# A change to a kernel

A Trainium2 kernel in raw Bass. Each change is traced through the code before it is run; then its result is given, and at the end why.

## The inputs

From the reference program:

~~~python
D_MODEL = 1024
BATCH = 1
SEQ = 256
DEPTH = 2
CHUNK = 64
MEM_LEN = 256
Q_BLOCK = 128
N_MIXERS = 2
DA_HEADS = 6
DA_HEAD_DIM = 64
DA_WIDTH = DA_HEADS * 2 * DA_HEAD_DIM
HG_HEADS = 6
HG_KEY_DIM = 128
HG_VAL_DIM = 128
HG_KEY_WIDTH = HG_HEADS * HG_KEY_DIM
HG_VAL_WIDTH = HG_HEADS * HG_VAL_DIM
MEM_HEADS = 4
MEM_HEAD_DIM = 64
MEM_WIDTH = MEM_HEADS * MEM_HEAD_DIM
MIX_WIDTH = DA_WIDTH + MEM_WIDTH
D_FF_DENSE = 2816
N_EXPERTS = 8
TOP_K = 2
D_FF_EXPERT = 3584
EPS = 1e-6
MASK_VALUE = -1e30
N_A = (DEPTH + 1) // 2
N_B = DEPTH // 2
F32 = jnp.float32
DEPTH_2 = 1
D_MIX = D_MODEL
GLA_HEADS = 4
GLA_DV = (D_MIX // 2) // GLA_HEADS
GLA_DK = GLA_DV // 2
GLA_GATE_RANK = 16
GLA_TAU = 16.0
GLA_CHUNK = 64
MOBA_HEADS = 8
MOBA_HD = (D_MIX - GLA_HEADS * GLA_DV) // MOBA_HEADS
MOBA_BLOCK = 256
MOBA_TOPK = 3
MOBA_QCHUNK = 8
REL_BUCKETS = 32
REL_MAX_DIST = 128
D_FF = 4 * D_MODEL
N_ADA = 6
GLA_QK_W = GLA_HEADS * GLA_DK
GLA_V_W = GLA_HEADS * GLA_DV
D_IN = sum(IN_WIDTHS)
def setup_inputs(seed=0):
    out = dict(first_inputs(seed))
    for name, value in second_inputs(seed + 1).items():
        if name != "x":
            out[name + "_2"] = value
    return out
def setup_inputs(seed=0):
    import zlib
    import numpy as np
    out = dict(_drawn_inputs(seed))
    spreads = {}
    factors = {'a_lam_k1': 3.059,
     'a_lam_q2': 3.217,
     'a_subln': 6.119,
     'a_mem_norm': 8.0,
     'b_norm_mix': 4.196,
     'b_out_norm': 8.0,
     'b_mem_norm': 8.0,
     'dense_norm': 4.298,
     'b_gla_gate_2': 3.188,
     'g_gla_out_2': 3.45,
     'moe_norm': 8.0}
    for name, (base, spread) in spreads.items():
        noise = np.random.default_rng([zlib.crc32(name.encode()), seed]).standard_normal(out[name].shape)
        drawn = base * np.exp(spread * noise) if base else spread * noise
        out[name] = __import__('jax').numpy.asarray(drawn.astype(out[name].dtype))
    for name, factor in factors.items():
        out[name] = (out[name] * factor).astype(out[name].dtype)
    return out
~~~

## The kernel

This version passes the check below. Parts that the changes do not touch are left out, as marked.

~~~python
from contextlib import ExitStack
import numpy as np
import concourse.bass as bass
from concourse import mybir
F32 = mybir.dt.float32
F32R = mybir.dt.float32r
BF16 = mybir.dt.bfloat16
I32 = mybir.dt.int32
U32 = mybir.dt.uint32
ALU = mybir.AluOpType
ACT = mybir.ActivationFunctionType
AX = mybir.AxisListType
P = 128
SEQ = 256
TILES = SEQ // P
D = 1024
KC = D // P
EPS = 1e-6
MASKED = -1e30
DA_HEADS = 6
DA_W = DA_HEADS * P
CHUNK = 64
LAM_INIT = 0.8 - 0.6 * float(np.exp(0.0))
MEM_PAIRS = 2
HG_HEADS = 6
HG_W = HG_HEADS * P
FF_DENSE = 2816
EXPERTS = 8
# ... lines 29 to 33 left out
GLA_RANK = 16
GLA_TAU = 16.0
MOBA_PAIRS = 4
BUCKETS = 32
MAX_DIST = 128
FF2 = 4096
# ... lines 40 to 45 stand in the diff
HID = 256
DENSE_STEPS = FF_DENSE // HID
EHID = 512
# ... lines 49 to 51 left out
C_IDENT, C_LATER, C_IOTA, C_TREE = 0, P, 2 * P, 3 * P
C_DIST = C_TREE + 8 * P
C_MASK = C_DIST + TILES * SEQ
C_BEFORE = C_MASK + TILES * SEQ
C_ALL = C_BEFORE + EXPERTS * EXPERTS
# ... lines 57 to 60 left out
def constants():
# ... lines 62 to 66 left out
    c[:, C_TREE:C_TREE + P] = np.eye(P)
    for level in range(7):
        s, t = a[:, None] >> level, a[None, :] >> level
# ... lines 70 to 77 stand in the diff
    exact = BUCKETS // 2
    ratio = np.maximum(n, 1).astype(np.float32) / exact
    large = exact + (np.log(ratio) / np.float32(np.log(MAX_DIST / exact)) * (BUCKETS - exact)).astype(np.int32)
    bucket = np.where(n < exact, n, np.minimum(large, BUCKETS - 1))
# ... lines 82 to 85 left out
class Signals:
    def __init__(self, who, semaphore, numbers):
        self.who, self.semaphore, self.numbers = who, semaphore, numbers
        self.name, self.sem, self.n = None, None, 0
    def stage(self, name):
        self.name = f"{self.who}_{name}"
        self.sem, self.n = self.semaphore(self.name), 0
# ... lines 93 to 98 left out
    def also(self, *label):
        self.numbers[label] = (self.name, self.n)
    def last(self):
        return self.sem, self.n
def program(nc, A, consts, buckets, out, semaphores, numbers, known, stages, capacity):
    ctx = ExitStack()
    def sb(name, shape, dt=F32, stack=ctx):
        return stack.enter_context(nc.sbuf_tensor(name, shape, dt))
    def semaphore(name):
# ... lines 108 to 110 left out
    def at(*label):
        if known is None:
            return semaphore("prep_dry"), 1
        name, n = known[label]
        return semaphore(name), n
    with ctx:
# ... lines 117 to 120 left out
        gain = sb("gain", [P, 2, D])
# ... lines 122 to 126 left out
        con = sb("con", [P, C_ALL])
        mix = sb("mix", [P, TILES, D])
        kv = sb("kv", [P, 2, TILES, 512])
        zero = sb("zero", [P, P], BF16)
        ones = sb("ones", [P, P])
        c_col = sb("c_col", [P, KC])
        one_row = sb("one_row", [P, 4 * N_ADA - 1])
        sumsq = sb("sumsq", [P, TILES])
# ... lines 135 to 147 stand in the diff
        proj = sb("proj", [P, TILES, 3584], F32, over)
        work = sb("work", [P, 9728], F32, over)
        over.close()
# ... lines 151 to 163 left out
        rows = sb("rows", [P, 2, D], F32, over)
# ... lines 165 to 193 left out
        bank = [ctx.enter_context(nc.psum_tensor(f"bank{i}", [P, 512], F32)) for i in range(8)]
# ... lines 195 to 197 left out
        rel_rows = nc.dram_tensor("rel_rows", (2 * MOBA_PAIRS, 2 * SEQ), F32, kind="Internal").ap()
# ... lines 199 to 205 left out
        B = {}
        b = 0
        for name, blocks in (("kv_a", 1), ("kv_b", 1), ("a_in", 5), ("a_out", 2), ("b_in", 7), ("b_out", 2),
                             ("in_2", 7), ("out_2", 2)):
            B[name] = b
            b += blocks
        class Ring:
            def __init__(self, name, first=0, credit=0):
                self.first, self.credit = first, credit
                self.landed = [semaphore(f"{name}landed{i}") for i in range(RING)]
                self.hi = semaphore(f"{name}hi_ready")
                self.lo = semaphore(f"{name}lo_ready")
                self.hi_used = semaphore(f"{name}unit_hi_used")
                self.used = semaphore(f"{name}unit_used")
        ring = Ring("")
        more_ring = Ring("more_", G["experts"], RING)
        block_out = semaphore("block_out")
        gain_in = [semaphore("gain_in0"), semaphore("gain_in1")]
        loaded = {n: semaphore(f"in_{n}") for n in
                  ("con", "ident", "x", "mem", "lam", "rel", "lb", "router", "c", "wgate", "bgate", "bias0", "bias1")}
        rel_stored = semaphore("rel_stored")
        h_stored = semaphore("h_stored")
        h_back = semaphore("h_back")
        y_cleared = semaphore("y_cleared")
# ... lines 230 to 236 left out
        def have(name):
            return name in stages
# ... lines 239 to 265 left out
        def part(buf, start, *dims):
            n = int(np.prod(dims))
            names = "abc"[:len(dims)]
            pattern = "p (" + " ".join(names) + ") -> p " + " ".join(names)
            return buf[:, start:start + n].rearrange(pattern, **dict(zip(names, dims)))
        class Pairs:
            def __init__(self, tag, n, qT, kT, q_cols, k_cols, probs, probsT, v, dv, first):
# ... lines 273 to 288 stand in the diff
                         [proj[:, t, q0 + i * P:q0 + (i + 1) * P] for i in range(MEM_PAIRS) for t in range(TILES)],
                         [kvl[:, t, i * P:(i + 1) * P] for i in range(MEM_PAIRS) for t in range(TILES)],
# ... lines 291 to 297 stand in the diff
                     [proj2[:, t, M0 + i * P:M0 + (i + 1) * P] for i in range(MOBA_PAIRS) for t in range(TILES)],
                     [proj2[:, t, M0 + 512 + i * P:M0 + 512 + (i + 1) * P] for i in range(MOBA_PAIRS) for t in range(TILES)],
                     [proj2[:, k, 0:1024].rearrange("p (m t s) -> p m t s", m=2, t=TILES) for k in range(2)],
                     [proj2[:, k, M0:M0 + 1024].rearrange("p (m t s) -> p m t s", m=2, t=TILES) for k in range(2)],
                     lambda i, m, t: proj2[:, t, M0 + 1024 + (2 * i + m) * 64:M0 + 1024 + (2 * i + m + 1) * 64], 64, 512)
        class Decayed:
            def __init__(self, tag, groups, per, place, keys, v, widths):
                self.tag, self.groups, self.per = tag, groups, per
                self.heads = groups * per
                n = groups * SEQ
                self.q, self.k, self.after, self.before = (part(place, i * n, groups, SEQ) for i in range(4))
                self.per_bank = 8 // per
                self.att = part(place, 4 * n, self.heads * TILES, P)
                self.cross = part(place, 4 * n + self.heads * TILES * P, self.heads, P)
                self.dq = [z[:, 0:n // 2].rearrange("p (g s) -> p g s", g=groups)
                           for z in (mix[:, :, :].rearrange("p t d -> p (t d)"), plain[:, 1])]
                self.dk = [z[:, 0:n].rearrange("p (g s) -> p g s", g=groups) for z in (keys, plain[:, 0])]
                self.v = v
                self.widths = widths
                if per == 1:
                    self.outs = [(h, t) for h in range(self.heads) for t in range(TILES)]
                else:
                    self.outs = [(per * g + hh, t) for hh in range(per) for g in range(groups) for t in range(TILES)]
# ... lines 321 to 342 left out
        taken = [taken_a, taken_b]
        pick = taken_a
        h_again = rows[:, :, :]
        def y_place(e, again):
            return y_dram.rearrange("(e two p) d -> p e two d", two=2, p=P)[:, bass.ds(e, 1), again, :].rearrange("p e d -> p (e d)")
# ... lines 348 to 350 left out
            def __init__(self, name):
                self.gated = semaphore(f"{name}_gated")
                self.hidden = semaphore(f"{name}_hidden")
                self.turned = semaphore(f"{name}_hidden_turned")
                self.hid_hi = semaphore(f"{name}_hidden_hi")
                self.hid_lo = semaphore(f"{name}_hidden_lo")
        class ExpertLoop(Loop):
            def __init__(self, name):
                super().__init__(name)
                self.picked = semaphore(f"{name}_picked")
                self.named = semaphore(f"{name}_tokens_named")
                self.listed = semaphore(f"{name}_tokens_listed")
                self.rows_in = [semaphore(f"{name}_rows_in{i}") for i in range(2)]
                self.rows_turned = semaphore(f"{name}_rows_turned")
                self.slots_hi = semaphore(f"{name}_slots_hi")
                self.slots_lo = semaphore(f"{name}_slots_lo")
                self.y_out = semaphore(f"{name}_y_out")
                self.y_stored = semaphore(f"{name}_y_stored")
                self.y_free = semaphore(f"{name}_y_free")
# ... lines 370 to 403 left out
                pool.tensor_tensor(o, a, b, ALU.mult).then_inc(S(tag, "keys", level), 1)
# ... lines 405 to 523 left out
        def _(pool):
# ... lines 525 to 552 left out
            for n, name in enumerate(("a_lam_q1", "a_lam_q2", "a_lam_k1", "a_lam_k2")):
                pool.dma_start(lam4[:, n, :], A[name][0].partition_broadcast(P)).then_inc(loaded["lam"], 16)
            pool.dma_start(lb[:, 0, :], A["b_lb_logits"].rearrange("l (h p) -> p (l h)", p=P),
                           allow_slow_non_contiguous=True).then_inc(loaded["lb"], 16)
            pool.dma_start(b_gate[:, :], A["b_gla_gate_2"].rearrange("l (g p) -> p (l g)", p=P),
                           allow_slow_non_contiguous=True).then_inc(loaded["bgate"], 16)
            pool.dma_start(c_col[:, :], A["c_2"].rearrange("b (k p) -> p (b k)", p=P),
                           allow_slow_non_contiguous=True).then_inc(loaded["c"], 16)
            pool.dma_start(con[:, P:C_ALL], consts[:, P:C_ALL]).then_inc(loaded["con"], 16)
            pool.wait_ge(*at("rel rows"))
            pool.dma_start(rel_rows, relout).then_inc(rel_stored, 16)
# ... lines 564 to 574 stand in the diff
                load_gain()
            if have("hgrn"):
                if have("ada"):
# ... lines 578 to 580 left out
            if have("route"):
                pool.wait_ge(*at("b_out", "added", 1))
                pool.dma_start(w_router[:, :, :], A["moe_router"].rearrange("l (k p) e -> p (l k) e", p=P)).then_inc(loaded["router"], 16)
# ... lines 584 to 589 left out
            if have("experts"):
# ... lines 591 to 598 left out
                def store(e):
                    pool.wait_ge(L.y_out, e + 2)
                    pool.dma_start(y_place(e, 0), y_rows[:, e % 2, :]).then_inc(L.y_stored, 16)
# ... lines 602 to 607 stand in the diff
                load_ada(pool, ada_first[:, :, :], 0)
                for e in range(EXPERTS):
                    if e + 3 < EXPERTS:
# ... lines 611 to 613 left out
                pool.wait_ge(*at("experts run"))
# ... lines 615 to 652 left out
        def flat(ap):
            return ap.rearrange("p a b -> p (a b)")
        NORM_BLOCKS = [(kc, t) for kc in range(KC) for t in range(TILES)]
        @block.scalar
        def _(act):
# ... lines 658 to 673 left out
            def norm(tag, src, junk, *waits):
# ... lines 675 to 678 left out
                for t in range(1 if halves(tag) else TILES):
                    if t == 0 or isinstance(tiles, list):
                        act.wait_ge(*(tiles[t] if isinstance(tiles, list) else tiles))
                    sq = act.activation(junk[:, t, 0:D], src[:, t, :], ACT.Square, accum_out=sumsq[:, t:t + 1])
# ... lines 683 to 685 left out
            def turn_split(tag, unit):
                act.wait_ge(ring.used, unit) if unit else None
                for n in range(4):
                    act.wait_ge(*at(tag, "turned", n))
                    act.activation(flat(hT_hi[:, 2 * n:2 * n + 2, :]), bank[6 + n % 2][:, :], ACT.Copy)\
                       .then_inc(S(tag, "hi", n), 1)
            def turn_copy(tag, dst, cols, scale=1.0):
                for n in range(0, cols, 512):
                    act.wait_ge(*at(tag, "turned", n // 512))
                    act.activation(dst[:, n:n + 512], bank[6 + n // 512 % 2][:, 0:min(512, cols - n)], ACT.Copy, scale=scale)\
                       .then_inc(S(tag, "taken", n // 512), 1)
# ... lines 697 to 703 stand in the diff
                    for t in range(TILES):
                        out_ = act.activation(dst[:, t, c:c + n], bank[2 * ((B[name] + j) % 3) + t][:, 0:n], ACT.Copy)
                    out_.then_inc(block_out, 1)
                for j, (c, n) in enumerate(COLS[name]):
                    for h in range(2 if j or name == "kv_a" else 0):
# ... lines 709 to 718 stand in the diff
                if before is not None:
                    head_norm(before)
                def exponentials(i):
                    k = i % 2
                    act.wait_ge(*at(a.tag, "max", i))
                    for m in range(2):
                        for t in range(TILES):
                            j = 2 * m + t
                            e = act.activation(a.probs[k][:, m, t, :], a.probs[k][:, m, t, :], ACT.Exp,
                                               bias=top[:, k, j:j + 1], accum_out=sums[:, i % 4, j:j + 1])
                    e.then_inc(S(a.tag, "exp", i), 1)
# ... lines 730 to 740 left out
            def head_norm(tag):
                act.wait_ge(*at(tag, "head variance"))
                act.activation(headsq[:, :], headsq[:, :], ACT.Sqrt).then_inc(S(tag, "head deviation"), 1)
# ... lines 744 to 780 left out
            def prepare():
# ... lines 782 to 786 left out
                act.activation(rel_places()[2], bank[0][0:8, :], ACT.Copy).then_inc(S("rel rows"), 1)
            if have("memory"):
# ... lines 789 to 791 left out
                product("kv_a", kv[:, 0], lambda: (norm("norm_a", x, mix, (loaded["x"], 16), at("norm_kv_b", "h")), begin("kv_b")))
                turn_split("norm_kv_b", G["kv_b"])
                product("kv_b", kv[:, 1], lambda: begin("a_in"))
            if have("a_in"):
# ... lines 796 to 809 stand in the diff
                act.activation(c_col[:, :], c_col[:, :], ACT.Silu).then_inc(S("ada", "c"), 1)
                begin("a_out")
                turn_split("mix_a", G["a_out"])
                product("a_out", None)
# ... lines 814 to 1001 left out
        def _(dve):
# ... lines 1003 to 1014 left out
            def gain_row(n, width=D):
                dve.wait_ge(gain_in[n % 2], 16 * (n // 2 + 1))
                return gain[:, n % 2, 0:width]
            def norm(tag, src, dst, n, ada_at=None):
# ... lines 1019 to 1024 left out
                dve.tensor_scalar(sumsq[:, :], sumsq[:, :], 1.0 / D, EPS, ALU.mult, ALU.add).then_inc(S(tag, "variance"), 1)
# ... lines 1026 to 1045 left out
                for t in range(TILES):
                    h = dve.tensor_tensor(dst[:, t, 0:D], dst[:, t, 0:D], ada[:, ada_at, :], ALU.add)
                h.then_inc(S(tag, "h"), 1)
            def turn_split(tag):
                for n in range(4):
# ... lines 1051 to 1057 stand in the diff
                    for t in range(TILES):
                        y = bank[2 * ((B[name] + j) % 3) + t][:, 0:n]
                        if gate is not None:
                            dve.tensor_tensor(mix[:, t, c:c + n], y, gate[:, c:c + n], ALU.mult).then_inc(S(), 1)
# ... lines 1062 to 1064 left out
                    o.then_inc(block_out, 1)
                    numbers[(name, "added", j)] = ("block_out", B[name] + j + 1)
                for j, (c, n) in enumerate(COLS[name]):
                    for h in range(2):
# ... lines 1069 to 1074 stand in the diff
                def scores(i):
                    k = i % 2
                    if bias == "distance":
                        slope = 2.0 ** (-8.0 * (i + 1) / DA_HEADS)
                        dve.scalar_tensor_tensor(out=flat(diff_bias), in0=con[:, C_DIST:C_DIST + 2 * SEQ], scalar=-slope,
                                                 in1=con[:, C_MASK:C_MASK + 2 * SEQ], op0=ALU.mult, op1=ALU.add).then_inc(S(), 1)
                        dve.wait_ge(*S.last())
                    if bias == "rows":
                        dve.wait_ge(loaded[f"bias{k}"], 32 * (i // 2 + 1))
# ... lines 1084 to 1280 left out
            if have("a_in"):
# ... lines 1282 to 1290 left out
                dve.tensor_tensor(neg_lam[:, 2:3], neg_lam[:, 1:2], neg_lam[:, 0:1], ALU.subtract).then_inc(S(), 1)
                dve.wait_ge(*S.last())
                dve.tensor_scalar(neg_lam[:, 2:3], neg_lam[:, 2:3], -LAM_INIT, None, ALU.add).then_inc(S(), 1)
                dve.wait_ge(*at("lb exp"))
                dve.reciprocal(lb[:, 2, :], lb[:, 1, :]).then_inc(S(), 1)
                dve.wait_ge(*S.last())
                dve.tensor_tensor(lb[:, 1, :], lb[:, 1, :], lb[:, 2, :], ALU.mult).then_inc(S(), 1)
                dve.wait_ge(*S.last())
                dve.tensor_tensor(lb[:, 2, :], lb[:, 1, :], lb[:, 1, :], ALU.subtract).then_inc(S(), 1)
# ... lines 1300 to 1316 stand in the diff
                turn_split("mix_a")
                product("a_out", True)
# ... lines 1319 to 1612 left out
        def _(pe):
            S = Signals("tensor", semaphore, numbers)
            S.stage("prep")
            def consume(R, g, rounds, products, between=None):
# ... lines 1617 to 1619 left out
                for out_, terms, start, stop in products:
                    for n, (hi, lo, c, w) in enumerate(terms):
                        pe.matmul(out_, hi, w_hi[:, s, c:c + w], start=(start and n == 0), stop=False, skip_group_check=True)
                        mm = pe.matmul(out_, lo, w_hi[:, s, c:c + w], start=False, stop=False, skip_group_check=True)
                mm.then_inc(R.hi_used, 1)
# ... lines 1625 to 1627 left out
                for out_, terms, start, stop in products:
                    for n, (hi, lo, c, w) in enumerate(terms):
                        mm = pe.matmul(out_, hi, w_lo[:, s, c:c + w], start=False, stop=(stop and n == len(terms) - 1),
                                       skip_group_check=True)
                mm.then_inc(R.used, 1)
# ... lines 1633 to 1642 stand in the diff
                        mm = pe.transpose(bank[6 + j % 2][:, c * P:(c + 1) * P], b, ident)
                    mm.then_inc(S(tag, "turned", j), 1)
# ... lines 1645 to 1659 stand in the diff
                        if j == 0:
                            pe.wait_ge(*at(tag, "taken", 2 * h + 1))
                        consume(ring, G[name] + 2 * j + h, 0,
                                [(bank[2 * (b % 3) + t][:, 0:n], columns_terms(h, t, n), h == 0, h == 1) for t in range(TILES)])
            def pairs(a, ready):
                turn(a.tag + "_q", a.q_cols, ready)
                last = (len(a.q_cols) - 1) // 4
                for j in range(max(0, last - 1), last + 1):
                    pe.wait_ge(*at(a.tag + "_q", "taken", j))
                turn(a.tag + "_k", a.k_cols, ready)
                pe.wait_ge(*at(a.tag + "_k", "taken", last))
                def scores(i):
                    k = i % 2
                    if i >= 2:
                        pe.wait_ge(*at(a.tag, "biased", i - 2))
                    for t in range(TILES):
                        for m in range(2):
                            r = slice(64 * m, 64 * m + 64)
                            mm = pe.matmul(bank[2 * k + m][:, t * SEQ:(t + 1) * SEQ], a.qT[r, i, t * P:(t + 1) * P],
                                           a.kT[r, i, :], start=True, stop=True)
                    mm.then_inc(S(a.tag, "scores", i), 1)
                def values(i):
# ... lines 1682 to 1792 left out
            if have("a_in"):
                S.stage("a_in")
                relx, onehot, _ = rel_places()
                pe.wait_ge(loaded["rel"], 32)
                pe.wait_ge(*at("relx"))
                pe.wait_ge(block_out, 1)
# ... lines 1799 to 1814 stand in the diff
                pe.wait_ge(*at("zero"))
                pe.wait_ge(loaded["con"], 16)
                turn_split("norm_dense", mix, at("norm_dense", "h"), 40)
# ... lines 1818 to 1820 left out
            if have("b_in"):
                S.stage("b_in")
                if have("ada"):
                    pe.wait_ge(ada_ready, ADA_ROWS)
                    for j in range(2 * N_ADA):
                        mm = pe.matmul(bank[0][0:2 * N_ADA, :], one_row[:, 2 * N_ADA - 1 - j:4 * N_ADA - 1 - j],
# ... lines 1827 to 1849 left out
            if have("route"):
# ... lines 1851 to 1865 left out
                for c, terms in enumerate((((later, 0),), ((ones[:, :], 0), (later, 1)), ((ones[:, :], 0), (ones[:, :], 1)))):
                    for n, (w, t) in enumerate(terms):
                        mm = pe.matmul(bank[1][:, c * EXPERTS:(c + 1) * EXPERTS], w, chosen[:, t, :],
                                       start=(n == 0), stop=(n == len(terms) - 1))
                mm.then_inc(S("route", "order"), 1)
            if have("experts"):
                S.stage("experts")
                def experts(R, L, again):
# ... lines 1874 to 1878 left out
                    def turn_hidden(p, n):
                        pe.wait_ge(L.hidden, n)
                        for k in range(4):
                            mm = pe.transpose(bank[2 * p][:, k * P:(k + 1) * P], e_hid[:, k * P:(k + 1) * P], ident)
                        mm.then_inc(L.turned, 1)
                    def down(h, n, g, rounds, first, last):
                        pe.wait_ge(L.hid_lo, n)
                        consume(R, g + h, rounds,
                                [(bank[4 + c][:, :], [(e_hid_hi[:, 2 * h + k, :], e_hid_lo[:, 2 * h + k, :], k * D + c * 512, 512)
                                                      for k in range(2)], first and h == 0, last and h == 1) for c in range(2)])
                    def name_tokens(first, end):
# ... lines 1890 to 1896 stand in the diff
                    def gather_rows(n):
                        pe.wait_ge(h_back, 16)
                        pe.wait_ge(L.picked, n)
                        for k in range(KC):
                            for t in range(TILES):
                                mm = pe.matmul(bank[6 + k // 4][:, k % 4 * P:(k % 4 + 1) * P], h_again[:, t, k * P:(k + 1) * P],
                                               pick[:, t, 0:P], start=(t == 0), stop=(t == 1))
                        mm.then_inc(L.rows_turned, 1)
                    def turn_rows(buffer, rows_in, n):
# ... lines 1906 to 1908 left out
                        for k in range(KC):
                            mm = pe.transpose(bank[6 + k // 4][:, k % 4 * P:(k % 4 + 1) * P],
                                              rows[:, buffer, k * P:(k + 1) * P], ident)
                        mm.then_inc(L.rows_turned, 1)
                    def first():
# ... lines 1914 to 2042 left out
def build(nc, shapes, known=None, stages=STAGES, capacity=CAPACITY):
    A = {n: nc.dram_tensor(f"in_{n}", s, F32, kind="ExternalInput").ap() for n, s in shapes.items()}
# ... lines 2045 to 2061 left out
~~~

## The check

Each version is built for the chip and then run in the instruction-level simulator with its race detector on. The run must end, and the outputs must be finite and agree with the reference within bounds. A version can fail by a data race, a semaphore race, a deadlock, NaN or inf, wrong values, a read of memory that it has not written, or a refusal by the build. The simulator fills memory that was never written with NaN and refuses most reads of bytes that still belong to an earlier tile. The race detector takes semaphore waits and drains, with what follows from them, as order. Queue order serves between TensorE's matmuls and transposes, except in the row-tile case below; on another engine it does not order a compute instruction's write after an earlier compute instruction's read, whatever the distance. It also counts as data races, when nothing orders them, two engines on one PSUM bank and 32-partition quadrant, reads included; two matmuls from different row tiles of one tiling mode into one bank and quadrant; and two Pool instructions in which different Q7 cores both read or both write the same 16 partitions, the cores being counted from each operand's start partition. A wait on an engine's compute instruction covers its earlier compute instructions. Most reads of SBUF or PSUM bytes last written under another tensor's name are refused, padding included.

## Change 1, to the kernel above

~~~diff
--- before.py
+++ after.py
@@ -40,6 +40,10 @@
 N_ADA = 6
 ADA_BUFFERS = 3
 PAIR_SCALE = 64 ** -0.5
+KEYS = (P, SEQ)
+KEYS_AT = (SEQ, 0)
+SEEN = P + SEQ
+HUGE = 3.0e38
 UNIT = 2048
 RING = 6
 SPLIT = 2
@@ -70,8 +74,9 @@
         c[:, C_TREE + (level + 1) * P:C_TREE + (level + 2) * P] = (t == s + 1) & (s % 2 == 0)
     for tile in range(TILES):
         q, k = tile * P + a[:, None], np.arange(SEQ)[None, :]
-        c[:, C_DIST + tile * SEQ:C_DIST + (tile + 1) * SEQ] = abs(q - k)
-        c[:, C_MASK + tile * SEQ:C_MASK + (tile + 1) * SEQ] = np.where(k // CHUNK <= q // CHUNK, 0.0, MASKED)
+        at = (TILES - 1 - tile) * SEQ
+        c[:, C_DIST + at:C_DIST + at + SEQ] = abs(q - k)
+        c[:, C_MASK + at:C_MASK + at + SEQ] = np.where(k // CHUNK <= q // CHUNK, 0.0, MASKED)
     e = np.arange(EXPERTS)
     c[:, C_BEFORE:] = (e[None, :] < e[:, None]).astype(np.float32).reshape(1, -1)
     n = np.arange(2 * SEQ) - (SEQ - 1)
@@ -135,13 +140,14 @@
         sums2 = sb("sums2", [P, 2, TILES])
         early = sb("early", [P, 16])
         rstd = sb("rstd", [P, TILES])
-        top = sb("top", [P, 2, 4])
-        sums = sb("sums", [P, 4, 4])
+        top = sb("top", [P, DA_HEADS + MEM_PAIRS, 4])
+        sums = sb("sums", [P, DA_HEADS + MEM_PAIRS, 4])
         headsq = sb("headsq", [P, TILES * HG_HEADS])
         neg_lam = sb("neg_lam", [P, 4])
         lb = sb("lb", [P, 4, HG_HEADS])
         b_gate = sb("b_gate", [P, 2])
         flag = sb("flag", [P, 2], I32)
+        y_zero = sb("y_zero", [P, 512])
         even = sb("even", [P, 32])
         ident = con[:, C_IDENT:C_IDENT + P]
         over = ExitStack()
@@ -273,16 +279,56 @@
                 self.tag, self.n, self.qT, self.kT = tag, n, qT, kT
                 self.q_cols, self.k_cols = q_cols, k_cols
                 self.probs, self.probsT, self.v, self.dv, self.first = probs, probsT, v, dv, first
-        diff_bias = part(work, 7168, TILES, SEQ)
-        diff_sum = part(work, 7680, 4, P)
+        class Item:
+            def __init__(self, n, tag, kind, q, k, probs, mixed, turned, v, dv, first):
+                self.n, self.tag, self.kind, self.q, self.k = n, tag, kind, q, k
+                self.probs, self.mixed, self.turned, self.v, self.dv, self.first = probs, mixed, turned, v, dv, first
+                self.scores = [bank[(2, 0)[n % 2] + m] for m in range(2)]
+                self.values = self.scores[0] if kind == "mem" else bank[6 + n % 2]
+            def keys(self, t):
+                return (t * SEQ, SEQ) if self.kind == "mem" else (KEYS_AT[t], KEYS[t])
+            def turns(self):
+                if self.kind == "mem":
+                    return [(bank[4 + m], s * SEQ + t * P, self.probs[m][:, t * SEQ + s * P:t * SEQ + (s + 1) * P])
+                            for m in range(2) for s in range(TILES) for t in range(TILES)]
+                b = bank[4 + self.n % 2]
+                return [(b, j * P, self.mixed[:, KEYS_AT[t] + s * P:KEYS_AT[t] + (s + 1) * P])
+                        for j, (s, t) in enumerate(((0, 0), (0, 1), (1, 1)))]
+            def products(self):
+                if self.kind == "mem":
+                    return [((2 * m + t) * 64, [(self.turned[:, m * 512 + s * SEQ + t * P:m * 512 + s * SEQ + (t + 1) * P], self.v(m, s))
+                                                for s in range(TILES)]) for m in range(2) for t in range(TILES)]
+                aT = [self.turned[:, j * P:(j + 1) * P] for j in range(3)]
+                return [(0, [(aT[0], self.v(0, 0))]), (P, [(aT[1], self.v(0, 0)), (aT[2], self.v(0, 1))])]
+        a_qT, a_kT = part(work, 0, DA_HEADS, SEQ), part(work, 1536, DA_HEADS, SEQ)
+        a_qmT, a_kmT = part(work, 3072, MEM_PAIRS, SEQ), part(work, 3584, MEM_PAIRS, SEQ)
+        def diff_bias(i):
+            return work[:, 4096 + i * SEEN:4096 + (i + 1) * SEEN]
+        diff_squares = work[:, 9472:9600]
+        def diff_item(i):
+            k = i % 2
+            p = work[:, 6400 + 2 * SEEN * k:6400 + 2 * SEEN * (k + 1)]
+            return Item(i, f"diff{i}", "diff", a_qT[:, i, :], a_kT[:, i, :], [p[:, 0:SEEN], p[:, SEEN:2 * SEEN]],
+                        work[:, 7936 + SEEN * k:7936 + SEEN * (k + 1)], work[:, 8704 + SEEN * k:8704 + SEEN * (k + 1)],
+                        lambda m, t: proj[:, t, 2 * DA_W + i * P:2 * DA_W + (i + 1) * P], P, i * P)
+        def a_mem_item(i):
+            kvl, at_ = kv[:, 0], (2048, 4096)[i]
+            p = work[:, at_:at_ + 1024]
+            return Item(DA_HEADS + i, f"a_mem{i}", "mem", a_qmT[:, i, :], a_kmT[:, i, :], [p[:, 0:512], p[:, 512:1024]], None,
+                        work[:, 1024 * i:1024 * (i + 1)],
+                        lambda m, t: kvl[:, t, 256 + (2 * i + m) * 64:256 + (2 * i + m + 1) * 64], 64, 768 + i * P)
+        a_items = [diff_item(i) for i in range(DA_HEADS)] + [a_mem_item(i) for i in range(MEM_PAIRS)]
+        def columns_of(buf, c0, heads):
+            return [buf[:, t, c0 + i * P:c0 + (i + 1) * P] for i in heads for t in range(TILES)]
+        A_TURNS = [(0, -1, columns_of(kv[:, 0], 0, range(2)), a_kmT, 1.0),
+                   (1, 0, columns_of(proj, 0, range(0, 2)), a_qT[:, 0:2, :], PAIR_SCALE),
+                   (1, 0, columns_of(proj, 0, range(2, 4)), a_qT[:, 2:4, :], PAIR_SCALE),
+                   (2, 1, columns_of(proj, 0, range(4, 6)), a_qT[:, 4:6, :], PAIR_SCALE),
+                   (2, 1, columns_of(proj, DA_W, range(0, 2)), a_kT[:, 0:2, :], 1.0),
+                   (3, 2, columns_of(proj, DA_W, range(2, 4)), a_kT[:, 2:4, :], 1.0),
+                   (3, 2, columns_of(proj, DA_W, range(4, 6)), a_kT[:, 4:6, :], 1.0),
+                   (4, 4, columns_of(proj, 3 * DA_W, range(2)), a_qmT, PAIR_SCALE)]
         head_scratch = part(work, 8192, TILES, HG_W)
-        y_zero = work[:, 8192:8192 + D]
-        diff = Pairs("diff", DA_HEADS, part(work, 0, DA_HEADS, SEQ), part(work, 1536, DA_HEADS, SEQ),
-                     [proj[:, t, i * P:(i + 1) * P] for i in range(DA_HEADS) for t in range(TILES)],
-                     [proj[:, t, DA_W + i * P:DA_W + (i + 1) * P] for i in range(DA_HEADS) for t in range(TILES)],
-                     [part(work, 3072 + 1024 * k, 2, TILES, SEQ) for k in range(2)],
-                     [part(work, 5120 + 1024 * k, 2, TILES, SEQ) for k in range(2)],
-                     lambda i, m, t: proj[:, t, 2 * DA_W + i * P:2 * DA_W + (i + 1) * P], P, 0)
         def memory_pairs(tag, layer, q0):
             kvl = kv[:, layer]
             return Pairs(tag, MEM_PAIRS, part(work, 0, MEM_PAIRS, SEQ), part(work, 512, MEM_PAIRS, SEQ),
@@ -291,7 +337,6 @@
                          [part(work, 3072 + 1024 * k, 2, TILES, SEQ) for k in range(2)],
                          [part(work, 5120 + 1024 * k, 2, TILES, SEQ) for k in range(2)],
                          lambda i, m, t: kvl[:, t, 256 + (2 * i + m) * 64:256 + (2 * i + m + 1) * 64], 64, 768)
-        a_mem = memory_pairs("a_mem", 0, 3 * DA_W)
         b_mem = memory_pairs("b_mem", 1, 4 * HG_W)
         M0 = 3 * 512 + GLA_RANK
         moba = Pairs("moba", MOBA_PAIRS, part(work2, 0, MOBA_PAIRS, SEQ), part(work2, 1024, MOBA_PAIRS, SEQ),
@@ -564,11 +609,12 @@
             if have("diff"):
                 load_gain()
             if have("experts"):
-                pool.memset(y_zero, 0.0).then_inc(S("y zero"), 1)
+                pool.memset(y_zero[:, :], 0.0).then_inc(S("y zero"), 1)
                 pool.wait_ge(*S.last())
                 pool.wait_ge(block_out, B["a_in"] + 5)
                 for e in range(EXPERTS):
-                    pool.dma_start(y_place(e, 1), y_zero).then_inc(y_cleared, 16)
+                    pool.dma_start(y_place(e, 1).rearrange("p (a d) -> p a d", a=2),
+                                   y_zero[:, :].unsqueeze(1).broadcast_to([P, 2, 512])).then_inc(y_cleared, 16)
             if have("dense"):
                 load_gain()
             if have("b_in"):
@@ -602,6 +648,7 @@
                     pool.wait_ge(L.y_stored, 16 * (e + 1))
                     pool.sem_inc(L.y_free, 1)
                 pool.wait_ge(h_stored, 16)
+                pool.wait_ge(y_cleared, 16 * EXPERTS)
                 pool.sem_inc(L.y_free, 2)
                 for e in range(3):
                     gather(e)
@@ -697,7 +744,7 @@
             def begin(name):
                 for h in range(2):
                     split_hi(ring, G[name] + h, 0, 4 * COLS[name][0][1])
-            def product(name, dst, meanwhile=None):
+            def product(name, dst, meanwhile=None, behind=None):
                 def leave(j):
                     c, n = COLS[name][j]
                     act.wait_ge(ring.used, G[name] + 2 * j + 2)
@@ -709,10 +756,42 @@
                         split_hi(ring, G[name] + 2 * j + h, 0, 4 * n)
                     if j > 0 and dst is not None:
                         leave(j - 1)
+                        if behind is not None:
+                            behind(j - 1)
                 if meanwhile is not None:
                     meanwhile()
                 if dst is not None:
                     leave(len(COLS[name]) - 1)
+            def early_turns(tag, turns, j):
+                for c, (after, _, _, dst, scale) in enumerate(turns):
+                    if after == j:
+                        act.wait_ge(*at(tag, "turned", c))
+                        act.activation(flat(dst), bank[6 + c % 2][:, 0:512], ACT.Copy, scale=scale).then_inc(S(tag, "taken", c), 1)
+            def exponentials(it, p_free):
+                act.wait_ge(*at(it.tag, "max"))
+                if p_free is not None:
+                    act.wait_ge(*p_free)
+                for m in range(2):
+                    for t in range(TILES):
+                        j, (c, n) = 2 * m + t, it.keys(t)
+                        p = it.probs[m][:, c:c + n]
+                        if it.kind == "mem":
+                            e = act.activation(p, it.scores[m][:, c:c + n], ACT.Exp, bias=top[:, it.n, j:j + 1],
+                                               accum_out=sums[:, it.n, j:j + 1])
+                        else:
+                            e = act.activation(p, p, ACT.Exp, bias=top[:, it.n, j:j + 1], scale=-1.0,
+                                               accum_out=sums[:, it.n, j:j + 1])
+                e.then_inc(S(it.tag, "exp"), 1)
+            def turned_out(it, free):
+                act.wait_ge(*at(it.tag, "turned"))
+                if free is not None:
+                    act.wait_ge(*free)
+                if it.kind == "mem":
+                    for m in range(2):
+                        c = act.activation(it.turned[:, m * 512:(m + 1) * 512], bank[4 + m][:, :], ACT.Copy)
+                else:
+                    c = act.activation(it.turned, bank[4 + it.n % 2][:, 0:SEEN], ACT.Copy)
+                c.then_inc(S(it.tag, "copied"), 1)
             def pairs(a, before=None):
                 turn_copy(a.tag + "_q", flat(a.qT), a.n * SEQ)
                 turn_copy(a.tag + "_k", flat(a.kT), a.n * SEQ)
@@ -796,14 +875,20 @@
                 S.stage("a_in")
                 prepare()
                 turn_split("norm_a", G["a_in"])
-                product("a_in", proj)
+                act.wait_ge(rel_stored, 16)
+                product("a_in", proj, lambda: exponentials(a_items[0], None), lambda j: early_turns("a_turn", A_TURNS, j))
             if have("diff"):
                 S.stage("diff")
-                act.wait_ge(rel_stored, 16)
-                pairs(diff)
-            if have("a_mem"):
-                S.stage("a_mem")
-                pairs(a_mem, "diff")
+                turned_out(a_items[0], None)
+                early_turns("a_turn", A_TURNS, 4)
+                exponentials(a_items[1], None)
+                for n in range(1, DA_HEADS):
+                    exponentials(a_items[n + 1], at(f"diff{DA_HEADS - 2}", "turned") if n + 1 == DA_HEADS else None)
+                    turned_out(a_items[n], at(f"diff{n - 2}", "values") if n >= 2 else None)
+                turned_out(a_items[DA_HEADS], at(f"diff{DA_HEADS - 1}", "scores"))
+                exponentials(a_items[DA_HEADS + 1], None)
+                head_norm("diff")
+                turned_out(a_items[DA_HEADS + 1], None)
             if have("a_out"):
                 S.stage("a_out")
                 act.wait_ge(loaded["c"], 16)
@@ -1051,7 +1136,61 @@
                     dve.wait_ge(*at(tag, "hi", n))
                     dve.tensor_tensor(flat(hT_lo[:, 2 * n:2 * n + 2, :]), bank[6 + n % 2][:, :],
                                       f32(flat(hT_hi[:, 2 * n:2 * n + 2, :])), ALU.subtract).then_inc(S(tag, "taken", n), 1)
-            def product(name, added, gate=None):
+            def biases(heads):
+                for i in heads:
+                    slope = 2.0 ** (-8.0 * (i + 1) / DA_HEADS)
+                    o = dve.scalar_tensor_tensor(out=diff_bias(i), in0=con[:, C_DIST:C_DIST + SEEN], scalar=-slope,
+                                                 in1=con[:, C_MASK:C_MASK + SEEN], op0=ALU.mult, op1=ALU.add)
+                o.then_inc(S("diff biases", heads[-1]), 1)
+            def maxima(it, bias=None):
+                dve.wait_ge(*at(it.tag, "scores"))
+                for m in range(2):
+                    if it.kind == "mem":
+                        o = dve.tensor_reduce(top[:, it.n, 2 * m:2 * m + 2], it.scores[m][:, :].rearrange("p (t s) -> p t s", t=TILES),
+                                              AX.X, ALU.max, negate=True)
+                    else:
+                        for t in range(TILES):
+                            j, (c, n) = 2 * m + t, it.keys(t)
+                            o = dve.tensor_tensor_reduce(it.probs[m][:, c:c + n], it.scores[m][:, c:c + n], bias[:, c:c + n],
+                                                         -1.0, HUGE, ALU.add, ALU.min, top[:, it.n, j:j + 1])
+                o.then_inc(S(it.tag, "max"), 1)
+            def mixed(it, free):
+                s0, s1 = sums[:, it.n, 0:2], sums[:, it.n, 2:4]
+                dve.wait_ge(*at(it.tag, "exp"))
+                dve.reciprocal(s1, s1).then_inc(S(), 1)
+                dve.wait_ge(*S.last())
+                dve.scalar_tensor_tensor(out=s1, in0=s1, scalar=neg_lam[:, 2:3], in1=s0, op0=ALU.mult, op1=ALU.mult).then_inc(S(), 1)
+                dve.wait_ge(*S.last())
+                if free is not None:
+                    dve.wait_ge(*free)
+                for t in range(TILES):
+                    c, n = it.keys(t)
+                    o = dve.scalar_tensor_tensor(out=it.mixed[:, c:c + n], in0=it.probs[1][:, c:c + n], scalar=s1[:, t:t + 1],
+                                                 in1=it.probs[0][:, c:c + n], op0=ALU.mult, op1=ALU.add)
+                o.then_inc(S(it.tag, "mixed"), 1)
+            def value_out(it):
+                o = it.values[:, 0:SEQ]
+                if it.kind == "diff":
+                    dve.wait_ge(*at(it.tag, "values"))
+                    dve.tensor_copy(mix[:, :, it.first:it.first + P], o.rearrange("p (t d) -> p t d", t=TILES)).then_inc(S(), 1)
+                    dve.wait_ge(*S.last())
+                    for t in range(TILES):
+                        q = dve.tensor_tensor_reduce(diff_squares, o[:, t * P:(t + 1) * P], mix[:, t, it.first:it.first + P], 1.0, 0.0,
+                                                     ALU.mult, ALU.add, headsq[:, 2 * it.n + t:2 * it.n + t + 1])
+                        q.then_inc(S(), 1)
+                        dve.wait_ge(*S.last())
+                else:
+                    r = sums[:, it.n, :]
+                    dve.wait_ge(*at(it.tag, "exp"))
+                    dve.reciprocal(r, r).then_inc(S(), 1)
+                    dve.wait_ge(*S.last())
+                    dve.wait_ge(*at(it.tag, "values"))
+                    dve.tensor_tensor(mix[:, :, it.first:it.first + P].rearrange("p t (m d) -> p m t d", m=2),
+                                      o.rearrange("p (m t d) -> p m t d", m=2, t=TILES),
+                                      r.rearrange("p (m t) -> p m t", m=2).unsqueeze(3).broadcast_to([P, 2, TILES, 64]),
+                                      ALU.mult).then_inc(S(), 1)
+                S.also(it.tag, "out")
+            def product(name, added, gate=None, behind=None):
                 def add(j):
                     c, n = COLS[name][j]
                     dve.wait_ge(ring.used, G[name] + 2 * j + 2)
@@ -1069,6 +1208,8 @@
                         split_lo(ring, G[name] + 2 * j + h, 0, 4 * n)
                     if added and j > 0:
                         add(j - 1)
+                    if behind is not None:
+                        behind(j)
                 if added:
                     add(len(COLS[name]) - 1)
             def pairs(a, bias=None, scale=PAIR_SCALE):
@@ -1300,17 +1441,45 @@
                 dve.wait_ge(*S.last())
                 dve.tensor_scalar(lb[:, 3, :], lb[:, 2, :], -1.0, 1.0, ALU.mult, ALU.add).then_inc(S(), 1)
                 turn_split("norm_a")
-                product("a_in", False)
+                def behind(j):
+                    if j == 1:
+                        dve.wait_ge(loaded["con"], 16)
+                    if j in (1, 2):
+                        biases(range(3 * j - 3, 3 * j))
+                product("a_in", False, behind=behind)
             if have("diff"):
                 S.stage("diff")
-                dve.wait_ge(loaded["con"], 16)
-                pairs(diff, "distance")
-                if have("experts"):
-                    dve.wait_ge(y_cleared, 16 * EXPERTS)
-                head_norm("diff", DA_HEADS, head_scratch, 3, S.last(), 1.0 - LAM_INIT)
-            if have("a_mem"):
-                S.stage("a_mem")
-                pairs(a_mem)
+                dve.wait_ge(*at("diff biases", 5))
+                maxima(a_items[0], diff_bias(0))
+                mixed(a_items[0], None)
+                maxima(a_items[1], diff_bias(1))
+                for n in range(1, DA_HEADS + MEM_PAIRS):
+                    if n + 1 < DA_HEADS + MEM_PAIRS:
+                        maxima(a_items[n + 1], diff_bias(n + 1))
+                    if n < DA_HEADS:
+                        mixed(a_items[n], at(f"diff{n - 2}", "turned") if n >= 2 else None)
+                    if n <= DA_HEADS:
+                        value_out(a_items[n - 1])
+                f = (1.0 - LAM_INIT) ** 2
+                s0 = sums[:, 0:DA_HEADS, 0:2]
+                sq = headsq[:, 0:2 * DA_HEADS].rearrange("p (i t) -> p i t", t=TILES)
+                dve.scalar_tensor_tensor(out=s0, in0=s0, scalar=EPS / f, in1=s0, op0=ALU.mult, op1=ALU.mult).then_inc(S(), 1)
+                dve.wait_ge(*S.last())
+                dve.scalar_tensor_tensor(out=sq, in0=sq, scalar=1.0 / (P * f), in1=s0, op0=ALU.mult, op1=ALU.add)\
+                   .then_inc(S("diff", "head variance"), 1)
+                dve.wait_ge(*at("diff", "head deviation"))
+                dve.reciprocal(headsq[:, :], headsq[:, :]).then_inc(S(), 1)
+                dve.wait_ge(*S.last())
+                g = gain_row(3, P)
+                for i in range(DA_HEADS):
+                    for t in range(TILES):
+                        o = mix[:, t, i * P:(i + 1) * P]
+                        o = dve.scalar_tensor_tensor(out=o, in0=o, scalar=headsq[:, 2 * i + t:2 * i + t + 1], in1=g,
+                                                     op0=ALU.mult, op1=ALU.mult)
+                o.then_inc(S("diff", "head normed"), 1)
+                S.also("gain used", 3)
+                for it in a_items[DA_HEADS:]:
+                    value_out(it)
             if have("a_out"):
                 S.also("mix_a")
                 S.stage("a_out")
@@ -1633,10 +1802,12 @@
             def columns_terms(h, t, n):
                 return [(hT_hi[:, 4 * h + k, t * P:(t + 1) * P], hT_lo[:, 4 * h + k, t * P:(t + 1) * P], k * n, n)
                         for k in range(4)]
-            def turn(tag, blocks, ready, rows=P):
+            def turn(tag, blocks, ready, rows=P, later=None):
                 pe.wait_ge(*ready)
                 for n in range(0, len(blocks), 4):
                     j = n // 4
+                    if later is not None and later[0] == j:
+                        pe.wait_ge(*later[1])
                     if j >= 2:
                         pe.wait_ge(*at(tag, "taken", j - 2))
                     for c, b in enumerate(blocks[n:n + 4]):
@@ -1645,15 +1816,50 @@
             def run_idle(count, b):
                 for _ in range(count):
                     pe.matmul(bank[b][:, :], zero[:, :], con[:, 0:SEQ].bitcast(BF16), start=True, stop=True, skip_group_check=True)
-            def turn_split(tag, src, ready, idle=0, idle_bank=6):
+            def turn_split(tag, src, ready, idle=0, idle_bank=6, later=None):
                 run_idle(idle, idle_bank)
-                turn(tag, [src[:, t, k * P:(k + 1) * P] for k, t in NORM_BLOCKS], ready)
+                turn(tag, [src[:, t, k * P:(k + 1) * P] for k, t in NORM_BLOCKS], ready, later=later)
             def turned(tag):
                 for j in (2, 3):
                     pe.wait_ge(*at(tag, "taken", j))
-            def product(name, tag):
+            def early_turns(tag, name, turns, j):
+                for c, (after, block_, blocks, _, _) in enumerate(turns):
+                    if after == j:
+                        pe.wait_ge(block_out, B[name] + block_ + 1)
+                        if c >= 2:
+                            pe.wait_ge(*at(tag, "taken", c - 2))
+                        for n, b in enumerate(blocks):
+                            mm = pe.transpose(bank[6 + c % 2][:, n * P:(n + 1) * P], b, ident)
+                        mm.then_inc(S(tag, "turned", c), 1)
+            def scores(it, free):
+                if free is not None:
+                    pe.wait_ge(*free)
+                for t in range(TILES):
+                    c, n = it.keys(t)
+                    for m in range(2):
+                        r = slice(64 * m, 64 * m + 64)
+                        mm = pe.matmul(it.scores[m][:, c:c + n], it.q[r, t * P:(t + 1) * P], it.k[r, 0:n], start=True, stop=True)
+                mm.then_inc(S(it.tag, "scores"), 1)
+            def turn_probs(it, free):
+                pe.wait_ge(*at(it.tag, "exp" if it.kind == "mem" else "mixed"))
+                if free is not None:
+                    pe.wait_ge(*free)
+                for b, c, src in it.turns():
+                    mm = pe.transpose(b[:, c:c + P], src, ident)
+                mm.then_inc(S(it.tag, "turned"), 1)
+            def value_products(it, free):
+                pe.wait_ge(*at(it.tag, "copied"))
+                if free is not None:
+                    pe.wait_ge(*free)
+                for c, terms in it.products():
+                    for n, (w, v) in enumerate(terms):
+                        mm = pe.matmul(it.values[:, c:c + it.dv], w, v, start=(n == 0), stop=(n == len(terms) - 1))
+                mm.then_inc(S(it.tag, "values"), 1)
+            def product(name, tag, behind=None):
                 for j, (c, n) in enumerate(COLS[name]):
                     b = B[name] + j
+                    if j > 0 and behind is not None:
+                        behind(j - 1)
                     if b >= 3:
                         pe.wait_ge(block_out, b - 2)
                     for h in range(2):
@@ -1799,16 +2005,34 @@
                 pe.matmul(bank[0][0:8, :], relx, onehot, start=True, stop=True).then_inc(S("rel product"), 1)
                 turn_split("norm_a", mix, at("norm_a", "h"))
                 pe.wait_ge(*at("rel rows"))
-                product("a_in", "norm_a")
+                def behind(j):
+                    early_turns("a_turn", "a_in", A_TURNS, j)
+                    if j == 3:
+                        pe.wait_ge(*at("a_turn", "taken", 4))
+                        scores(a_items[0], None)
+                product("a_in", "norm_a", behind)
             if have("diff"):
                 S.stage("diff")
-                pairs(diff, (block_out, B["a_in"] + 5))
-            if have("a_mem"):
-                S.stage("a_mem")
-                pairs(a_mem, at("diff", "out", DA_HEADS - 1))
+                N = DA_HEADS + MEM_PAIRS
+                turn_probs(a_items[0], (block_out, B["a_in"] + 4))
+                scores(a_items[1], (block_out, B["a_in"] + 5))
+                early_turns("a_turn", "a_in", A_TURNS, 4)
+                pe.wait_ge(*at("a_turn", "taken", 6))
+                for n in range(1, N):
+                    if n + 1 < N:
+                        if n + 1 == DA_HEADS:
+                            pe.wait_ge(*at("a_turn", "taken", 7))
+                        was = a_items[n - 1]
+                        scores(a_items[n + 1], at(was.tag, "exp" if was.kind == "mem" else "max"))
+                    turn_probs(a_items[n], at(a_items[n - 1].tag, "copied") if n >= DA_HEADS else
+                               at(a_items[n - 2].tag, "copied") if n >= 2 else None)
+                    if n == 1:
+                        pe.wait_ge(*at("a_turn", "taken", 7))
+                    value_products(a_items[n - 1], at(a_items[n - 3].tag, "out") if n >= 3 else None)
+                value_products(a_items[N - 1], None)
             if have("a_out"):
                 S.stage("a_out")
-                turn_split("mix_a", mix, at("mix_a"))
+                turn_split("mix_a", mix, at("diff", "head normed"), later=(3, at("mix_a")))
                 product("a_out", "mix_a")
             if have("dense"):
                 S.stage("dense")
@@ -1890,7 +2114,7 @@
                         pe.wait_ge(L.picked, 1 if first == 0 else 2)
                         for e in range(first, end):
                             for t in range(TILES):
-                                number = con[:, C_DIST + t * SEQ:C_DIST + t * SEQ + 1]
+                                number = con[:, C_DIST + (TILES - 1 - t) * SEQ:C_DIST + (TILES - 1 - t) * SEQ + 1]
                                 mm = pe.matmul(bank[2 if e == 0 else 3][:, e:e + 1], pick[:, t, e * P:(e + 1) * P], number,
                                                start=(t == 0), stop=(t == 1))
                         mm.then_inc(L.named, 1)
~~~

### Trace

1. Hunks in order.
 - Constants: KEYS, KEYS_AT, SEEN=384, HUGE.
 - C_DIST/C_MASK tables store tile 1 at column 0 and tile 0 at 256.
 - top and sums get 8 rows; new y_zero [P,512].
 - `Item`, the buffers inside work and A_TURNS replace two `Pairs`.
 - Pool: y_zero memset and broadcast DMA; y_cleared wait moved to experts.
 - ACT: product gets `behind`; early_turns, exponentials, turned_out; new a_in/diff order.
 - DVE: biases, maxima, mixed, value_out, new head norm.
 - PE: `later`, early_turns, scores, turn_probs, value_products, new order; name_tokens index.

2. Tables. `at = (TILES - 1 - tile) * SEQ` puts tile 1 at 0..255 and tile 0 at 256..511. KEYS_AT=(256,0), KEYS=(128,256), so tile 0 uses 256..383 and holds keys 0..127, all that its rows may see. SEEN=384 covers both. name_tokens reads `(TILES - 1 - t) * SEQ`, column 0, which is still t*128+row. Further readers in left-out lines cannot be judged.

3. Work map in columns: qT 0–1536, kT 1536–3072, qmT 3072–3584, kmT 3584–4096, biases 4096–6400, probs 6400–7936, mixed 7936–8704, turned 8704–9472, squares 9472–9600, of 9728. Reuse: a_mem0 probs 2048–3072 (kT heads 2..5), a_mem1 probs 4096–5120 (biases 0..2), a_mem0 turned 0–1024, a_mem1 turned 1024–2048.

4. Does a turn read a column that has not left its bank? a_in is blocks b=2..6 of 512 columns. q heads 0–3 lie in block 0, q 4–5 and k 0–1 in block 1, k 2–5 in block 2, mem q (2304–2559) in block 4. The block_ fields 0,0,1,1,2,2,4 match, and PE waits `block_out` at 3,3,4,4,5,5,7. The kv turn waits for 2. Banks 6/7 are free first, because product at j=0 waits on norm_a taken 1 and 3; from c=2 on, taken c-2 is awaited.

5. Can the a_in interleave lock? PE j=4 runs behind(3): needs block_out 5 (ACT leave(2), its j=3) and taken 3,4 (ACT early_turns(2), same trip). ACT leave(2) needs only PE block 2, already issued at PE j=2. ACT at j=4 splits block 4, does leave(3) and early_turns(3), then exponentials(item 0), which needs DVE max, which needs PE scores at behind(3) and DVE's own loop finished. DVE's split_lo of block 4 needs ACT's split_hi, issued before the exponentials. PE block 4 needs those splits and block_out 4. No cycle.

6. Could biases hit the rel_places data? ACT waits `rel_stored` before product, so every split_hi for j=1 follows it; DVE runs biases only from j=1, after split_lo, which subtracts what split_hi produced. The body of split_lo is left out, but it needs that order. `loaded["con"]` is awaited at j==1. The first ACT write, kmT, also follows rel_stored.

7. Banks of scores: items 0,2,4,6 use 2,3; odd ones 0,1. Item 0 follows block_out≥5, which is block b=4 leaving banks 2,3. Item 1 waits 7, block b=6 leaving 0,1. scores(n+1) waits max of n-1. Each m has its own bank, so row tiles 0–63 and 64–127 never meet in a bank. Transposes: bank 4 waits block_out 6; bank 5 comes after 7; then copied(n-2), and copied(n-1) for mem items that use both 4 and 5.

8. Values: item 0 in bank 6 waits taken 6 and taken 7; from n=3, out of n-3 guards. Memory values go into scores[0], bank 2 or 0: copied follows turned, which follows exp, which follows max, so both readers are done. a_out starts with banks 2,3 only after turn 3, which waits for `mix_a`, after the last value_out.

9. Does DVE overwrite probs that DVE still reads? maxima(2) writes slot 0, last read by mixed(0). PE turn_probs(0) waits mixed(0) and is issued before scores(2), and maxima(2) waits scores(2). The same holds for n+1=5. Closed transitively, not by DVE's queue.

10. Reused buffers for memory. exp(6) waits diff4 turned; PE at n=4 issues scores(5) before turn_probs(4), so all kT readers are covered. turned_out(6) waits diff5 scores and so frees qT; turned_out(7) is later on ACT. exp(7) waits max 7, which is after maxima 0..2 on DVE. mixed buffers wait turned(n-2), turned buffers wait values(n-2).

11. Diff-stage cycle check. n=1: ACT exp(2) needs max 2, DVE max 2 needs scores(2), PE needs max 0. DVE mixed(1) needs exp(1), already done. value_out(0) needs values(0), needing copied(0). Last: PE scores(7) after max 5; turn_probs(6) after exp 6 and copied 5; ACT head_norm needs variance, which needs values(5) from PE n=6; then turned_out(7) frees values(7). DVE value_out(6,7) comes after head normed. It runs out.

12. Arithmetic. tensor_tensor_reduce stores -(s+b) and its minimum -max; Exp with scale -1 and bias -max gives exp(s+b-max). q is scaled once, in the turn copy. mixed is p0 + p1·(-lam·s0/s1), so output is s0 times the true one; adding EPS·s0² and dividing by f=(1-LAM_INIT)² restores the norm and factor. headsq 2i+t matches sums[:, i, 0:2]. Masked: 1e30 < HUGE, exp gives 0, and each row has seen keys. Memory views (m t d) match j=2m+t.

13. Operands: one PSUM input per DVE instruction, fp32, all starting at partition 0; the Trainium skill allows one PSUM tensor input for VectorE. headsq and squares are waited after each write. Gain row 3 waits gain_in[1] at 32 and records "gain used".

14. y_zero is now its own tensor, written by the memset, waited, then read twice per row by the broadcast; a DMA source may repeat, per the Trainium skill. The moved y_cleared wait of 128 stands before y_free and before Pool's gathers. Growth is about 2.2 KB per partition; the total cannot be formed from the printed lines.

15. Turn of mix_a: groups 0–2 cover columns 0–767 and wait "head normed"; group 3 covers 768–1023 and waits `mix_a`. Banks 6,7 were read by value_outs before that signal.

16. No fault found. The riskiest access is exp(6) writing over kT, closed by `at(f"diff{DA_HEADS - 2}", "turned")` with scores(5) issued ahead of it. What remains is unseen lines: SBUF room and other users of the reordered tables. The forecast is a pass.

Verdict before the run: it passes the check (chance of passing: 80 in 100).

### Result

The version passed the check.

## Why change 1 passed

A near version failed with a data race:

~~~text
PsumBankConflict: PSUM bank conflict (core 0): DVE READ(bank6) and the earlier PE WRITE(bank6) both use PSUM bank 6, partitions 0-31, and nothing orders them: the earlier instruction is PE instruction #521 and engine DVE is only synchronized with PE instructions through #509.
Prior Instruction I-11423 :  PE Matmult out=[dt.float32@bank6_set+384:[[512, 128], [1, 128]]] in=[dt.float32@con_set:[[2496, 128], [1, 128]], dt.float32@mix_set+1152:[[2048, 128], [1, 128]]] start_tensor_calc=True stop_tensor_calc=True is_transpose=True tile_size=(128, 128) tile_position=(0, 0)  update:S[tensor_a_out]++1
[cut]
~~~

From that version to this one:

~~~diff
--- before.py
+++ after.py
@@ -285,5 +285,5 @@
                 self.probs, self.mixed, self.turned, self.v, self.dv, self.first = probs, mixed, turned, v, dv, first
                 self.scores = [bank[(2, 0)[n % 2] + m] for m in range(2)]
-                self.values = bank[6 + n % 2]
+                self.values = self.scores[0] if kind == "mem" else bank[6 + n % 2]
             def keys(self, t):
                 return (t * SEQ, SEQ) if self.kind == "mem" else (KEYS_AT[t], KEYS[t])
@@ -2030,5 +2030,5 @@
                         pe.wait_ge(*at("a_turn", "taken", 7))
                     value_products(a_items[n - 1], at(a_items[n - 3].tag, "out") if n >= 3 else None)
-                value_products(a_items[N - 1], at(a_items[N - 3].tag, "out"))
+                value_products(a_items[N - 1], None)
             if have("a_out"):
                 S.stage("a_out")
~~~

The place most easily broken is the start of `a_out`. `turn_split("mix_a", mix, at("diff", "head normed"), later=(3, at("mix_a")))` lets PE write groups 0 to 2 into banks 6 and 7 once the differential heads are normed. DVE issues `value_out` for the two memory items only after that signal.

The line that keeps this right is `self.values = self.scores[0] if kind == "mem" else bank[6 + n % 2]`. Items 6 and 7 therefore read banks 2 and 0. The values of items 0 to 5 in banks 6 and 7 are read before "head variance", so before "head normed". Product `a_out` begins in banks 2 and 3, after group 3 has waited for `mix_a`.

The near version had `self.values = bank[6 + n % 2]`, which put item 6 in bank 6. Its message shows a `tensor_a_out` transpose writing bank 6 at +384 from mix+1152: group 0, last block, column block 1 of tile 1. DVE had been synchronized with PE only through #509, not #521. The DVE reader is cut; it is likely `value_out` of item 6.

The deciding rule is the check's: two engines on one PSUM bank and quadrant need an order, reads included. The PSUM skill page calls such an overlap a hardware error.

The trace in hindsight. Steps 8 and 15 together decided it: memory values lie in bank 2 or 0, and the early turns use banks 6 and 7. Step 15's "Banks 6,7 were read by value_outs before that signal" holds for items 0 to 5 at "head normed"; it did not add that the memory reads come after that signal and are safe only by step 8's banks. Step 16 named another access as the riskiest. 

The pass settles, for this check, the open doubts about SBUF room, the unseen body of split_lo and the unseen readers of the reordered tables. Steps 2, 6 and 14 rested partly on left-out lines, and step 4's 512-column blocks on an unprinted COLS.

To carry over. When a later stage's PSUM writes are let in on an earlier signal, list every read or write by another engine that this signal does not cover, above all those still to be issued after it, and check that each lies in another bank or 32-partition quadrant, or is otherwise ordered.
